# A change to a kernel

A Trainium2 kernel in raw Bass. Each change is traced through the code before it is run; then its result is given, and at the end why.

## The inputs

From the reference program:

~~~python
D_MODEL = 1024
BATCH = 1
SEQ = 512
DEPTH = 1
CHUNK = 64
BAND_CHUNKS = 9
ATTN_HEADS = 8
HEAD_DIM = 64
ATTN_WIDTH = ATTN_HEADS * HEAD_DIM
POOL_WINDOWS = (2, 4, 8, 16)
POOL_GROUPS = len(POOL_WINDOWS)
POOL_WIDTH = D_MODEL // 2
POOL_GROUP_DIM = POOL_WIDTH // POOL_GROUPS
MAX_REL_DIST = 256
N_REL = 2 * MAX_REL_DIST + 1
D_FF = 2816
CONV_WIDTH = 3
N_BRANCH = 2
IN_WIDTH = 3 * ATTN_WIDTH + POOL_WIDTH + N_BRANCH * D_MODEL
EPS = 1e-6
D_MIX = D_MODEL
D_PLE = 256
DA = D_MIX // 2
HA = 4
DA_V = DA // HA
DA_QK = DA_V // 2
DB = D_MIX - DA
HB = 16
DB_H = DB // HB
D_IN = 3 * DA + 3 * DB
GRID_W = 64
WIN_R = 8
WIN_C = 16
Q_COLS = 16
K_COLS = 32
ROPE_THETA = 10000.0
Q_BLOCK = 128
NEG = -1e30
N_GROUPS = 4
EXPERTS_PER_GROUP = 8
N_EXPERTS = N_GROUPS * EXPERTS_PER_GROUP
TOP_K = 2
D_EXPERT = 512
MOE_BLOCK = 128
_drawn_inputs = setup_inputs
def setup_inputs(seed=0):
    out = dict(first_inputs(seed))
    for name, value in second_inputs(seed + 1).items():
        if name != "x":
            out[name + "_2"] = value
    return out
def setup_inputs(seed=0):
    import zlib
    import numpy as np
    out = dict(_drawn_inputs(seed))
    spreads = {}
    factors = {'b_gate': 7.363,
     'rel_bias': 3.162,
     'conv_b': 3.314,
     'g_mix_2': 3.873,
     'g_qa_2': 4.955,
     'g_ka_2': 4.646,
     'lam_q1_2': 3.019,
     'g_sub_2': 5.012,
     'g_qb_2': 8.0,
     'g_kb_2': 8.0,
     'rpb_2': 5.716,
     'g_ffn_2': 3.219,
     'g_plg_2': 32.985,
     'g_ple_2': 35.725}
    for name, (base, spread) in spreads.items():
        noise = np.random.default_rng([zlib.crc32(name.encode()), seed]).standard_normal(out[name].shape)
        drawn = base * np.exp(spread * noise) if base else spread * noise
        out[name] = __import__('jax').numpy.asarray(drawn.astype(out[name].dtype))
    for name, factor in factors.items():
        out[name] = (out[name] * factor).astype(out[name].dtype)
    return out
~~~

## The kernel

This version passes the check below. Parts that the changes do not touch are left out, as marked.

~~~python
import itertools
from collections import deque
from contextlib import ExitStack
import numpy as np
import concourse.bass as bass
from concourse import mybir
F32 = mybir.dt.float32
F32R = mybir.dt.float32r
I32 = mybir.dt.int32
ACT = mybir.ActivationFunctionType
ALU = mybir.AluOpType
AX = mybir.AxisListType.X
NTOK, D = 512, 1024
TT, KD = 4, 8
UNIT = 2048
NS = 4
NSPLIT = 3
M_SZ = 47168
SPLIT0 = NS * UNIT
HT0 = SPLIT0 + NSPLIT * 2 * UNIT
R0 = HT0 + 8192
A0 = 14336
NATILE = 6
NS_MOE = 7
# ... lines 25 to 31 stand in the diff
EPS = 1e-6
NEG = -1e30
LAM0 = 0.8 - 0.6 * float(np.exp(0.0))
KB = [0, 8, 24, 32]
COLS = {}
_o = 0
for _n, _w in (("b_gate", 16), ("pool_scale", 4), ("conv_w", 132), ("conv_b", 44), ("g_sub", 1), ("g_qb", 1),
               ("g_kb", 1)):
    COLS[_n] = (_o, _w)
    _o += _w
NCOLS = _o
ROWS = {}
_o = 0
for _n, _w in (("qa", 64), ("ka", 64), ("lq1", 64), ("lk1", 64), ("lq2", 64), ("lk2", 64)):
    ROWS[_n] = (_o, _w)
    _o += _w
NROWS = _o
BIG = {"mix_post": 0, "ffn_post": 1024, "ple": 2048}
for _i, _n in enumerate(("mix_pre", "ffn_pre", "mix2", "ffn2", "plg")):
    BIG[_n] = 3072 + NROWS + 1024 * _i
CST = {}
_o = 0
for _n, _w in (("ident", 128), ("eps", 1), ("tri", 128), ("ones", 128), ("iota", 64), ("thr", 8), ("cnt", 64),
               ("cos", 128), ("sin", 128)):
    CST[_n] = (_o, _w)
    _o += _w
NCST, NFIRST = _o, 129
def ffn_order():
    steps = [([0, 1, 2], [0, 1])]
    for n in range(1, 5):
        steps.append(([2 * n + 1, 2 * n + 2], [2 * n, 2 * n + 1] if n < 4 else [8]))
    steps.append(([], [9, 10]))
    return steps
OUT2 = (0, 2, 1, 3)
def unit_order():
# ... lines 67 to 75 left out
    keys += [("out2", i) for i in OUT2]
    ndense = len(keys)
    keys.append(("ple", 0))
    for p in range(NPAIR + 1):
        if p < NPAIR:
# ... lines 81 to 103 left out
        ins.then_inc(self.sem, 1)
        self.n += 1
def build(nc, x_d, wd, w1_d, w3_d, w2_d, cols_d, rows_d, cst_d, wr_d, wpg_d, pT_d, tb_d, nb_d, out_d):
    with ExitStack() as ctx:
        def sb(name, shape, dt=F32):
            return ctx.enter_context(nc.sbuf_tensor(name, shape, dt))
        def sem(name):
            return ctx.enter_context(nc.semaphore(name))
        X = sb("X", [128, TT, D])
        cols = sb("cols", [128, NCOLS])
        rows = sb("rows", [128, NROWS])
        rowb = sb("rowb", [128, D])
        cst = sb("cst", [128, NCST])
        wr = sb("wr", [128, KD, 36])
        wpg = sb("wpg", [128, 4, 128])
        st = sb("st", [128, 1536])
        nex_i = sb("nex_i", [1, 1], I32)
        with ExitStack() as s:
            junk = s.enter_context(nc.sbuf_tensor("junk", [128, 2, D], mybir.dt.bfloat16))
        spare = sb("spare", [128, D + 16])
        def overlay(name, o, *shape, dt=F32R):
            with ExitStack() as s:
                if o:
                    s.enter_context(nc.sbuf_tensor(name + "_before", [128, o], F32))
                return s.enter_context(nc.sbuf_tensor(name, [128, *shape], dt))
        HTH, HTL = overlay("HTH", HT0, KD, NTOK), overlay("HTL", HT0 + 4096, KD, NTOK)
        w_hi = [overlay(f"w_hi{i}", SPLIT0 + 2 * UNIT * i, UNIT) for i in range(NSPLIT)]
        w_lo = [overlay(f"w_lo{i}", SPLIT0 + 2 * UNIT * i + UNIT, UNIT) for i in range(NSPLIT)]
        w_hi.append(overlay("w_hi3", R0, UNIT))
        w_lo.append(overlay("w_lo3", R0 + 6144, UNIT))
        AH, AL = overlay("AH", R0, NATILE, NTOK), overlay("AL", R0 + NATILE * NTOK, NATILE, NTOK)
# ... lines 135 to 144 stand in the diff
        YBH, YBL = overlay("YBH", R0 + 6144, 4, NTOK + 16), overlay("YBL", R0 + 10304, 4, NTOK)
        M = sb("M", [128, M_SZ])
        bank = [ctx.enter_context(nc.psum_tensor(f"bank{i}", [128, 512], F32)) for i in range(8)]
        def col(name, i=0, n=1):
            o = COLS[name][0]
            return cols[:, o + i:o + i + n]
        def row(name):
            o, w = ROWS[name]
            return rows[:, o:o + w]
        def con(name):
            o, w = CST[name]
            return cst[:, o:o + w]
        ident = con("ident")
        iota = con("iota")
        def mem(o, *shape):
            n = int(np.prod(shape))
            assert o + n <= M_SZ, (o, shape)
            v = M[:, o:o + n]
            if len(shape) == 2:
                v = v.rearrange("p (a b) -> p a b", a=shape[0])
            if len(shape) == 3:
                v = v.rearrange("p (a b c) -> p a b c", a=shape[0], b=shape[1])
            return v
        def region(o, *shape):
            return mem(R0 + o, *shape)
        def area(o, *shape):
            return mem(A0 + o, *shape)
        o_st = [0]
        def stat(n=1):
            a = st[:, o_st[0]:o_st[0] + n]
            o_st[0] += n
# ... lines 176 to 179 left out
        w_ready = [sem(f"w_ready{i}") for i in range(ROUTE_SLOT + 1)]
# ... lines 181 to 204 left out
        m_s, m_sw, m_yh = sem("m_s"), sem("m_sw"), sem("m_yh")
        pl_row, pl_sum, pl_sqrt, d_pn, d_xs = (sem(n) for n in ("pl_row", "pl_sum", "pl_sqrt", "d_pn", "d_xs"))
        d_ple = [sem(f"d_ple{t}") for t in range(TT)]
        ple_d = nc.dram_tensor("ple_raw", (NTOK, D), F32).ap()
        xs_d = nc.dram_tensor("xs_parts", (2, 128, TT, D), F32).ap()
# ... lines 210 to 351 left out
            if i >= 3 and (i - 3) % 4 == 0:
                ps.put(("no", (i - 3) // 4), [6 + (i - 3) // 4 % 2], counted=False)
            if 2 <= i <= len(NBR) + 1:
                for half in range(2):
                    ps.put(("nt", i - 2, half), [NBR_BANKS["nt"][i - 2][half] if i < 4 else next(nt_turn)])
        out2_banks = [1, 2, 6, 0, 5, 3, 4, 7]
        for t in range(TT):
            for h in range(2):
                ps.put(("o2", t, h), [out2_banks[2 * t + h]])
        for t in range(TT):
            for h in range(2):
                ps.put(("n", 3, t, h), [out2_banks[2 * t + h]])
        ROUTE_AT = iter(out2_banks * 2)
        for t in range(TT):
            ps.put(("rl", t), [next(ROUTE_AT)])
        for key in ("rlt", ("pl", 0, 0), ("pl", 0, 1), ("pl", 1, 0), ("pl", 1, 1), "rk", ("pl", 2, 0)):
            ps.put(key, [next(ROUTE_AT)])
        def steps_of(p, n):
            return [[("up", 1, p, 0), ("up", 1, p, 1)], [("up", 3, p, 0), ("up", 3, p, 1)],
                    [("down", p - 1, 0), ("down", p - 1, 1)] if p else []][n]
        def scatter(k, *pieces):
            return [("sc", k, n // 2, n % 2) for n in pieces if k >= 0]
        LEFT = range(5, 8)
        MOE = [("one_hot", 0)] + [("gx", 0, kp) for kp in range(4)]
        for i in range(NPAIR // 2):
            p, g = 2 * i, i + 1
            def gather(*kps):
                return [("gx", g, kp) for kp in kps if g < NPAIR // 2]
            turned = [("gs", 2 * g), ("gs", 2 * g + 1)] if g < NPAIR // 2 else []
            nxt = [("one_hot", g + 1)] if g + 1 < NPAIR // 2 else []
            if i == 0:
                MOE += steps_of(0, 0) + steps_of(0, 1) + [("gs", 0), ("gs", 1), ("one_hot", 1), ("tu", 0)]
# ... lines 384 to 394 stand in the diff
            if what == "gx" and at[0] == 0:
                ps.put((what, *at), [next(ROUTE_AT)])
            elif what == "sc0":
                ps.put(("sc", 8, *at))
            elif what in ("gx", "gs", "tu", "sc") and not (what == "sc" and at[0] == 8 and 2 * at[1] + at[2] in LEFT):
                ps.put((what, *at))
            if what == "up" and at[2] == 0:
                ps.put((f"h{at[0]}", at[1]))
            if what == "down" and at[1] == 0:
                ps.put(("y2", at[0], 0))
                ps.put(("y2", at[0], 1))
        END = [("n", 0), ("a", 0), ("n", 1), ("b", 0), ("n", 2), ("a", 1), ("b", 1), ("c0", 0), ("c0", 1), ("a", 2), ("n", 3), ("c1", 0),
               ("c1", 1), ("b", 2), ("c0", 2), ("c1", 2), ("a", 3), ("b", 3), ("c0", 3), ("c1", 3)]
        END_N, END_PG = ((0, 1), (3, 0), (1, 4), (3, 0)), (2, 5, 6, 7)
        OUT = [(n, t, 0, 512) for n in range(2) for t in range(TT)][:-1] + [(1, 3, 0, 256), (1, 3, 256, 256)]
        sc8 = [ps.at["sc", 8, t, h][0] for t in range(TT) for h in range(2)]
        for what, t in END:
            if what == "n":
                for h in range(2):
                    ps.put(("n", 4, t, h), [sc8[END_N[t][h]]])
            elif what == "a":
                ps.put(("pg", 0, t, 0), [sc8[END_PG[t]]])
        for i, (n, t, o, w) in enumerate(OUT[TT:]):
            ps.put(("pg", n, t, o), [sc8[i]])
        def claim(e, key):
            b, _, emptied = ps.at[key]
            if emptied:
                e.wait_ge(out_of[b], emptied)
            return bank[b], full[b]
        def filled(e, key):
            b, n, _ = ps.at[key]
            e.wait_ge(full[b], n + 1)
            return bank[b], out_of[b]
        def held(key):
            b = ps.at[key][0]
            return bank[b], out_of[b]
        def fills_of(key):
            return full[ps.at[key][0]]
        def taken(e, key):
            b, _, n = ps.at[key]
            e.wait_ge(out_of[b], n + 1)
        keys, NDENSE = unit_order()
        unit = {key: n for n, key in enumerate(keys)}
        dense_at = {key: n for n, key in enumerate(k for k in keys if k[0] != "e")}
        slots = [M[:, i * UNIT:(i + 1) * UNIT] for i in range(NS_MOE)]
        slots += [area(o, UNIT) for o in (20480, 13312, 24576, 13312 + UNIT, 13312 + 2 * UNIT, 30784, 28736, 11264)]
        def source(key):
            if key[0] != "e":
                return wd[dense_at[key], :, :]
            _, w, e, kh = key
            return {1: w1_d, 2: w2_d, 3: w3_d}[w][e, kh, :, :]
        A_TWO, TWO = unit["ap", 1], unit["in2", 9]
        rounds = [0] * (ROUTE_SLOT + 1)
        slot_of, slot_round, slot_after, last_in = {}, {}, {}, {}
        for n in range(NDENSE):
            b = n if n < NS else (n - TWO) % 2 if n >= TWO else (2, 3, 1, 0)[(n - A_TWO) % 4] if n >= A_TWO else n % 2
            slot_of[n], slot_round[n], slot_after[n] = b, rounds[b], last_in.get(b)
# ... lines 452 to 459 stand in the diff
            while open_slots and to_place:
                n = to_place.popleft()
                slot_of[n], slot_after[n] = open_slots.popleft()
                slot_round[n] = rounds[slot_of[n]]
                rounds[slot_of[n]] += 1
        def leave(key):
            n = unit[key]
            if slot_of[n] not in ONCE:
                open_slots.append((slot_of[n], n))
            place()
        place()
        def units_of(what, at):
            w, p, kh = at if what == "up" else (2, *at)
            return [("e", w, 2 * p + s, kh) for s in range(2)]
        leave(("ple", 0))
        for what, *at in MOE:
            if what in ("up", "down"):
                for key in units_of(what, at):
                    leave(key)
        assert len(slot_of) == len(keys)
        read_by, nused = {}, 0
        for hp, i in enumerate((0, 3, 5, 6)):
            read_by["in", i] = ("k", hp)
        read_by["in", 1] = read_by["in", 2] = ("v", 3)
        read_by["in", 4], read_by["in", 7] = ("u", 1), ("u", 3)
        for i in range(4):
            read_by["ap", i], read_by["ga", i], read_by["gb", i] = ("y", i, 1, 1), ("g", i, 0, 1), ("g", i, 1, 1)
        read_by["wo", 1], read_by["wo", 2], read_by["wo", 3] = ("wo", 3, 0), ("wo", 3, 1), ("wo", 3, 1)
        for s, (us, ds) in enumerate(FFN):
            for u in us:
                read_by["uv", u], read_by["ug", u] = ("uv", 2 * u + 1), ("ug", 2 * u + 1)
# ... lines 491 to 496 left out
        read_by["out2", 0], read_by["out2", 2] = ("o2a", 3, 0), ("o2a", 3, 1)
        read_by["out2", 1], read_by["out2", 3] = ("o2", 3, 0), ("o2", 3, 1)
# ... lines 499 to 501 left out
        for what, *at in MOE:
# ... lines 503 to 511 left out
            else:
                b, n, _ = ps.at[by]
                e.wait_ge(full[b], n + 1)
        def unit_ready(e, n):
            e.wait_ge(w_ready[slot_of[n]], 16 * (slot_round[n] + 1))
        SPLIT_BUF = [n % NSPLIT for n in range(69)] + [0, 2, 0, 3]
        plg_split = {unit["plg", i]: i for i in range(4)}
        def split_index(n):
            return n if n < NDENSE else NDENSE + plg_split[n]
        def split_bufs(n):
            if n < NDENSE:
                return w_hi[SPLIT_BUF[n]], w_lo[SPLIT_BUF[n]]
            return PH[plg_split[n]], PL[slot_of[n]]
        def split_act(e, n):
            hi, _ = split_bufs(n)
            unit_ready(e, n)
            e.activation(hi[:, :], slots[slot_of[n]], ACT.Copy).then_inc(split_hi_done, 1)
        def split_dve(e, n):
            hi, lo = split_bufs(n)
            e.wait_ge(split_hi_done, split_index(n) + 1)
            e.tensor_tensor(lo[:, :], slots[slot_of[n]], hi[:, :], ALU.subtract).then_inc(split_lo_done, 1)
        def next_split_act(e, key):
            unit_read(e, key)
            split_act(e, unit[key] + NSPLIT)
        def next_split_dve(e, key):
            split_dve(e, unit[key] + NSPLIT)
        def split_ready(e, key):
            e.wait_ge(split_lo_done, split_index(unit[key]) + 1)
        def parts(key, k):
            hi, lo = split_bufs(unit[key])
            return (v[:, :].rearrange("p (k n) -> p k n", k=k) for v in (hi, lo))
        FACC = region(6144, 4, 1024)
# ... lines 544 to 550 stand in the diff
        NORM_ST = [[[stat(), stat(), stat()] for _ in range(TT)] for _ in range(5)]
        eps = con("eps")
        def norm_xs(R, t):
            return NORM_XS[R][t % len(NORM_XS[R])]
        def ht_place(t, h):
            return slice(None), slice(4 * h, 4 * h + 4), slice(t * 128, (t + 1) * 128)
        def load_gain(e, R):
            o = BIG[GAIN_OF[R]]
            e.dma_start(GAIN[R][:, :], rows_d[:, o:o + D].to_broadcast([128, D])).then_inc(d_gain if R else d_gain_first, 16)
        def norm_act(e, R, t, s):
            ss, sq, r = NORM_ST[R][t]
            if s == 0:
                if R == 0:
                    e.wait_ge(d_x[t], 16)
                    e.wait_ge(d_ident, 16)
                if R == 4:
                    taken(e, ("sc", 8, t, 0))
                    taken(e, ("sc", 8, t, 1))
                if R in (1, 2):
                    e.wait_ge(xadd, 4 * (R - 1) + t + 1)
                if R == 3:
                    taken(e, ("o2", t, 0))
                    taken(e, ("o2", t, 1))
                act_own.mark(e.activation(junk[:, 0, :], X[:, t, :], ACT.Square, accum_out=ss))
                e.wait_ge(act_own.sem, act_own.n)
                e.activation(sq, ss, ACT.Sqrt, scale=1.0 / D, bias=eps).then_inc(n_sqrt, 1)
            if s == 3 and R != 3:
                for h in range(2):
                    b, _ = filled(e, ("n", R, t, h))
                    e.activation(HTH[ht_place(t, h)], b[:, :].rearrange("p (k n) -> p k n", k=4), ACT.Copy).then_inc(n_hi, 1)
            if s == 3 and R == 3:
                b, empties = filled(e, ("n", 3, t, 0))
                e.activation(XNT[ht_place(t, 0)], b[:, :].rearrange("p (k n) -> p k n", k=4), ACT.Copy).then_inc(empties, 1)
# ... lines 584 to 603 left out
        def keep_act(e, t):
            e.wait_ge(n_scaled, 4 * 3 + t + 1)
            filled(e, ("o2a", 3, 1))
            e.activation(XSH[:, t, :], norm_xs(3, t), ACT.Copy).then_inc(n_keep_hi, 1)
# ... lines 608 to 630 left out
        def res_act(e, Q, t, s):
            ss2, m1, sq, r = RES_ST[Q][t]
            if s == 0 and Q == 0:
# ... lines 634 to 637 left out
                act_own.mark(e.activation(m1, ss2[:, 1:2], ACT.Identity, scale=1.0 / D, bias=eps))
                e.wait_ge(act_own.sem, act_own.n)
                e.activation(sq, ss2[:, 0:1], ACT.Sqrt, scale=1.0 / D, bias=m1).then_inc(r_sqrt, 1)
            if s == 0 and Q == 1:
# ... lines 642 to 645 left out
                e.activation(sq, ss2[:, 0:1], ACT.Sqrt, scale=1.0 / D, bias=eps).then_inc(r_sqrt, 1)
# ... lines 647 to 740 left out
        def evac_act(e, dst, key, scale=None):
            b, empties = filled(e, key)
            e.activation(dst, b[:, :], ACT.Copy, **({} if scale is None else {"scale": scale})).then_inc(empties, 1)
        def evac_dve(e, dst, key, scale=None):
            b, empties = filled(e, key)
            if scale is None:
                e.tensor_copy(dst, b[:, :]).then_inc(empties, 1)
            else:
                e.tensor_scalar(dst, b[:, :], scale, None, ALU.mult).then_inc(empties, 1)
# ... lines 750 to 769 left out
        def load_row(e, name):
            o = BIG[name]
            e.dma_start(rowb[:, :], rows_d[:, o:o + D].to_broadcast([128, D])).then_inc(d_rowb, 16)
        def first_loads_pool(e):
# ... lines 774 to 782 left out
            e.dma_start(PL_GAIN, rows_d[:, o:o + D].to_broadcast([128, D])).then_inc(d_pT, 16)
# ... lines 784 to 910 left out
        SC = [mem(2 * UNIT + 512 * i, 512) for i in range(2)]
        P_BUF = [mem(2 * UNIT + 1024 + 512 * i, 512) for i in range(3)]
        PT_BUF = [mem(2 * UNIT + 2560 + 512 * i, 512) for i in range(3)]
# ... lines 914 to 976 left out
        def att_act(e):
            e.wait_ge(split_lo_done, NS)
            for i in range(len(ATT) + 3):
                if i < len(ATT):
# ... lines 981 to 985 left out
                    e.activation(P_BUF[i % 3][:, 0:nk], SC[i % 2][:, 0:nk], ACT.Exp, scale=-1.0, bias=nm,
                                 accum_out=rs).then_inc(a_exp, 1)
                if 2 <= i <= len(ATT) + 1:
# ... lines 989 to 993 left out
                    e.activation(PT_BUF[j % 3][:, 0:nk], b[:, 0:nk], ACT.Copy).then_inc(empties, 1)
                if i in YA_AT:
                    hp = YA_AT[i]
                    e.wait_ge(a_pv, 8 * hp + 8)
                    e.activation(ya[0][hp], held(("ao", hp))[0][:, :], ACT.Copy).then_inc(ya_hi, 1)
# ... lines 999 to 1004 left out
                if i in MIX_AT:
                    g = MIX_AT[i]
                    b, _ = filled(e, ("mix", g))
                    e.activation(yb[0][g], b[:, :], ACT.Copy, scale=col("pool_scale", g)).then_inc(mix_hi, 1)
# ... lines 1009 to 1045 left out
        def att_pool(e):
# ... lines 1047 to 1052 left out
            for g in range(4):
# ... lines 1054 to 1058 left out
                for s in range(g + 1):
                    d, nxt = 1 << s, SUMS[s % 2]
                    lo += d
                    pool_own.mark(e.tensor_tensor(nxt[:, lo:528], cur[:, lo:528], cur[:, lo - d:528 - d], ALU.add))
                    e.wait_ge(pool_own.sem, pool_own.n)
                    cur = nxt
# ... lines 1065 to 1098 left out
        def gate_act(e):
# ... lines 1100 to 1104 left out
            for i in range(4):
                if i:
                    next_split_act(e, ("ap", i))
                for q, name in enumerate(("ga", "gb")):
# ... lines 1109 to 1119 left out
                    if i == 3 and q == 0:
                        filled(e, ("y", 3, 1, 1))
                        for n in range(4):
                            e.wait_ge(mixed, n + 1)
                            e.activation(MIXH[:, n, :], MT[:, n, :], ACT.Copy).then_inc(mt_hi, 1)
            for n in range(4, 8):
                e.wait_ge(mixed, n + 1)
                filled(e, ("g", 3, 1, 1))
                e.activation(HTH[:, n, :], MT[:, n, :], ACT.Copy).then_inc(mt_hi, 1)
# ... lines 1129 to 1270 left out
        def conv_act(e, key, z, n):
            b, _ = filled(e, key)
            e.activation(z, b[:, :], ACT.Identity, bias=col("conv_b", n), scale=col("conv_w", 88 + n)).then_inc(f_c1, 1)
# ... lines 1274 to 1290 left out
        def high_act(e, n):
# ... lines 1292 to 1294 left out
            e.activation(AH[:, n % NATILE, :], ZG[n % 4], ACT.Copy).then_inc(f_hi, 1)
# ... lines 1296 to 1372 left out
        SPL = [SPLIT0 + 2 * UNIT * i for i in range(3)]
# ... lines 1374 to 1419 left out
        def qk_act(e):
            for G in (0, 1, None):
                u = 4 if G is None else 2 * G
                next_split_act(e, ("in2", u))
                for n in range(TT + 1):
# ... lines 1425 to 1432 left out
                    if n and G is not None:
# ... lines 1434 to 1436 left out
                        e.activation(sq, ss, ACT.Sqrt, scale=1.0 / 64, bias=eps).then_inc(h_sqrt, 1)
# ... lines 1438 to 1440 left out
        def qk_turn_act(e, x):
# ... lines 1442 to 1446 left out
            scale = (0.125, 1.0, gq, col("g_kb"))[G]
            e.activation(dst[:, :, t * 128:(t + 1) * 128], b[:, :].rearrange("p (k n) -> p k n", k=4), ACT.Copy,
                         scale=scale).then_inc(empties, 1)
# ... lines 1450 to 1527 left out
        def woven_act(e, key):
# ... lines 1529 to 1539 left out
            e.activation(qb_place(G, t), b[:, :], ACT.Copy).then_inc(empties, 1)
# ... lines 1541 to 1546 left out
        def vb_act(e, key):
            for dst, src, last, empties in vb_parts(e, key):
                a = e.activation(dst, src, ACT.Copy)
# ... lines 1550 to 1562 left out
        def qb_root_act(e, G):
            ss, sq, r = QB_ST[G - 2]
            e.wait_ge(h_ms, 4 * G + 4)
            e.activation(sq, ss, ACT.Sqrt, scale=1.0 / 32, bias=eps).then_inc(h_sqrt, 1)
# ... lines 1567 to 1576 left out
        WT = [mem(3 * UNIT + 1024, 512), mem(3 * UNIT + 1536, 512), wpg[:, :, :].rearrange("p a b -> p (a b)")]
        E1 = [mem(2 * UNIT + 512 * i, 512) for i in range(3)]
        E2 = [mem(2 * UNIT + 1536 + 512 * i, 512) for i in range(3)]
        QM = [region(2048 * i, 4, 512) for i in range(2)]
        NB = [mem(SPL[2], 4, 3, 256), mem(2 * UNIT, 4, 3, 256)]
# ... lines 1582 to 1652 left out
        def oa_root_act(e, hs):
# ... lines 1654 to 1656 left out
            e.activation(sd[:, at], ss[:, at], ACT.Sqrt, scale=1.0 / 128, bias=eps).then_inc(o_sqrt, 1)
# ... lines 1658 to 1668 left out
        def oa_hi_act(e, h):
# ... lines 1670 to 1673 left out
            e.activation(HTH[:, h, :], b[:, :], ACT.Copy, scale=gs_).then_inc(o_hi, 1)
# ... lines 1675 to 1780 left out
        N_P = [rowb[:, :].rearrange("p (a b) -> p a b", a=4), region(5120, 4, 256), mem(3 * UNIT + 1024, 4, 256)]
        N_PT = [spare[:, 0:D].rearrange("p (a b) -> p a b", a=8), region(10240, 8, 128)]
# ... lines 1783 to 1813 left out
        def nbr_pe(e):
            for i in range(len(NBR) + 3):
# ... lines 1816 to 1827 left out
                for t, h, low in O2A_PARTS.get(i, ()):
                    if low:
                        split_ready(e, ("out2", 2 * h))
                        gemm_rows_part(e, ("out2", 2 * h), t, held(("o2a", t, h))[0], 1).then_inc(fills_of(("o2a", t, h)), 1)
                    else:
# ... lines 1833 to 1835 left out
                        high_ready(e, ("out2", 2 * h))
                        gemm_rows_part(e, ("out2", 2 * h), t, claim(e, ("o2a", t, h))[0], 0)
# ... lines 1838 to 1862 left out
        def nbr_exp_act(e, i):
# ... lines 1864 to 1866 left out
            for g in range(4):
                taken(e, ("ns", i, g // 2))
                e.activation(N_P[i % 3][:, g, :], N_SC[i % 2][:, g, :], ACT.Exp, scale=-1.0, bias=nm[:, g:g + 1],
                             accum_out=rs[:, g:g + 1]).then_inc(n_exp, 1)
        def nbr_act(e):
            taken(e, ("do", 3))
            for i in range(len(NBR) + 3):
# ... lines 1874 to 1879 left out
                if i >= 3 and NBR[i - 3][1] == 3:
                    hg = NBR[i - 3][0]
                    e.wait_ge(n_pv, i - 2)
                    for jj in range(4):
                        b, _ = held(("no", hg))
                        e.activation(catR[0][:, 4 + hg, :, 16 * jj:16 * jj + 16],
                                     b[:, jj * 128:(jj + 1) * 128].rearrange("p (r c) -> p r c", c=16),
                                     ACT.Copy).then_inc(no_hi, 1)
                if 2 <= i <= len(NBR) + 1:
# ... lines 1889 to 1891 left out
                    for half in range(2):
                        b, empties = filled(e, ("nt", j, half))
                        e.activation(N_PT[j % 2][:, 4 * half:4 * half + 4, :], b[:, :].rearrange("p (g q) -> p g q", g=4),
                                     ACT.Copy).then_inc(empties, 1)
                if i in O2_SPLIT:
# ... lines 1897 to 1902 left out
                    split_act(e, unit["out2", O2_SPLIT[i]])
# ... lines 1904 to 1916 left out
        def nbr_dve(e):
            for i in range(len(NBR) + 3):
# ... lines 1919 to 1933 left out
                if i - 1 in O2_SPLIT:
                    split_dve(e, unit["out2", O2_SPLIT[i - 1]])
# ... lines 1936 to 1946 left out
        def out2_pe(e):
            for hg in range(3):
                taken(e, ("no", hg))
            for h in range(2):
                split_ready(e, ("out2", 2 * h + 1))
                gemm3_rows(e, ("out2", 2 * h + 1), 4, 0, claim(e, ("o2", 0, h))[0], range(3))
            taken(e, ("no", 3))
            for t in range(TT):
                for h in range(2):
                    b, fills = claim(e, ("o2", t, h)) if t else (bank[ps.at["o2", 0, h][0]], fills_of(("o2", 0, h)))
                    gemm3_rows(e, ("out2", 2 * h + 1), 4, t, b, range(4) if t else [3]).then_inc(fills, 1)
# ... lines 1958 to 1989 left out
        def out2_pool(e):
# ... lines 1991 to 1998 left out
            e.dma_start(rowb[:, :], rows_d[:, o:o + D].to_broadcast([128, D])).then_inc(d_rowb, 16)
            for i, x in enumerate((XSH, XSL)):
                e.dma_start(xs_d[i], x[:, :, :].bitcast(F32)).then_inc(d_xs, 16)
        def expert_loads(e):
            ahead = range(NDENSE + 1, NDENSE + 1 + NAHEAD)
            rank = {"free": 0, "nbr": 2, "out2": 3, "logits": 4}
            for n in sorted(ahead, key=lambda n: rank.get(slot_after[n], 1)) + list(range(NDENSE + 1 + NAHEAD, len(keys))):
                before = slot_after[n]
                if before == "nbr":
# ... lines 2008 to 2010 left out
                elif before == "out2":
                    filled(e, ("o2", 3, 1))
                elif before == "logits":
                    filled(e, ("rl", TT - 1))
                elif before == "free":
# ... lines 2016 to 2021 left out
        rt_at = [area(26624, 1600), 0]
# ... lines 2023 to 2046 left out
        def ple_loads(e):
            filled(e, ("h3", NPAIR - 1))
# ... lines 2049 to 2075 left out
        def route_act(e):
            for t in range(TT):
                b, empties = filled(e, ("rl", t))
                e.activation(LT[0:36, t * 128:(t + 1) * 128], b[0:36, 0:128], ACT.Copy).then_inc(empties, 1)
# ... lines 2080 to 2170 left out
        XET = [area(22528 + 2048 * i, 8, 256) for i in range(2)]
        Sw = area(9216, 4, 4 * C)
        SG = [area(19456 + 512 * i, 512) for i in range(2)]
        HD = [area(28736 + 512 * i, 512) for i in range(2)]
        hT = [area(29760 + 512 * i, 512) for i in range(2)]
        WC = [stat() for _ in range(NPAIR)]
        STAGE = [area(19456, 1024), area(10240, 1024), LT]
        PN = area(22528, 4, 1024)
# ... lines 2179 to 2183 left out
        def sc_done(e, p):
            filled(e, ("sc", scat_of[p], 3, 1))
        def moe_pe(e):
            for what, *at in MOE:
# ... lines 2188 to 2198 left out
                if what == "tu":
                    p, = at
                    b, fills = claim(e, ("tu", p))
# ... lines 2202 to 2209 left out
                if what == "sc0":
# ... lines 2211 to 2234 left out
                unit_ready(e, unit[key])
            for k in range(4):
                for s, key in enumerate(ks):
                    m = e.matmul(b[64 * s:64 * s + 64, :], Xe[:, 4 * kh + k, o + C * s:o + C * s + C],
                                 unit_w(key, 4)[:, k, :], start=(kh == 0 and k == 0), stop=(kh == 1 and k == 3))
            m.then_inc(fills if kh else w_used, 1)
        def down_pe(e, p, kh):
            if kh == 0:
                for h in range(2):
                    claim(e, ("y2", p, h))
                taken(e, ("tu", p))
            ks = units_of("down", (p, kh))
            for key in ks:
                unit_ready(e, unit[key])
            for k, h in [(0, 0), (1, 0), (0, 1), (1, 1)] if (p, kh) == (NPAIR - 1, 1) else [(0, 0), (0, 1), (1, 0), (1, 1)]:
                b = bank[ps.at["y2", p, h][0]]
                for s, key in enumerate(ks):
                    kk = 2 * kh + k
                    m = e.matmul(b[64 * s:64 * s + 64, :], hT[p % 2][:, kk * 128 + 64 * s:kk * 128 + 64 * s + 64],
                                 unit_w(key, 2)[:, k, h * 512:(h + 1) * 512], start=(kk == 0), stop=(kk == 3))
                if kh == 1 and k == 1:
                    m.then_inc(fills_of(("y2", p, h)), 1)
            if kh == 0:
                m.then_inc(w_used, 1)
        def scatter_pe(e, i, t, h):
            if (t, h) == (0, 0):
                for p in SCAT[i]:
                    taken(e, ("gs", p))
                    for hh in range(2):
                        taken(e, ("y2", p, hh))
            left = i == 8 and 2 * t + h in LEFT
# ... lines 2266 to 2278 stand in the diff
                e.wait_ge(d_pT, 48)
            early = (t, h) in PL_AT.values()
            if t == h == 0:
                e.wait_ge(d_pT, 64)
            w = unit_w(("ple", 0), 2)
            b, fills = claim(e, ("pl", t, h))
            for k in range(2):
                m = e.matmul(b[:, :], (pT_early if early else pT)[k][:, t * 128:(t + 1) * 128], w[:, k, h * 512:(h + 1) * 512], start=(k == 0), stop=(k == 1))
            m.then_inc(fills, 1)
        def ple_act(e, t, h):
            b, empties = filled(e, ("pl", t, h))
            if t == h == 0:
                filled(e, ("o2", 3, 1))
            if t == 1 and h == 0:
                for n in range(TT):
                    filled(e, ("rl", n))
            at = TT * h + t
            e.wait_ge(act_own.sem, act_own.n)
            act_own.mark(e.activation(junk[:, 0, 0:512], b[:, :], ACT.Square, accum_out=PL_ST[0][:, at:at + 1]))
            e.activation(STAGE[t][:, h * 512:(h + 1) * 512], b[:, :], ACT.Copy).then_inc(empties, 1)
        def ple_dve(e, t):
            e.wait_ge(d_rowb, 48)
            w = 512 * (2 if t < 2 else 1)
            for h in range(w // 512):
                taken(e, ("pl", t, h))
            e.tensor_tensor(STAGE[t][:, 0:w], STAGE[t][:, 0:w], rowb[:, 0:w], ALU.mult).then_inc(pl_row, 1)
            if t == 2:
                ss, sq, r = PL_ST
                e.tensor_tensor(ss[:, 0:TT], ss[:, 0:TT], ss[:, TT:2 * TT], ALU.add).then_inc(pl_sum, 1)
        def ple_pool(e, t):
            e.wait_ge(pl_row, t + 1)
            w = 512 * (2 if t < 2 else 1)
            e.dma_start(ple_d[t * 128:(t + 1) * 128, 0:w], STAGE[t][:, 0:w]).then_inc(d_ple[t], 16)
        def moe_act(e):
            for what, *at in MOE:
                if what == "gx":
                    g, kp = at
                    b, empties = filled(e, ("gx", g, kp))
                    if g >= 2:
                        filled(e, ("h3", 2 * g - 3))
                    e.activation(XET[g % 2][:, 2 * kp:2 * kp + 2, :].rearrange("p k n -> p (k n)"), b[:, :],
                                 ACT.Copy).then_inc(empties, 1)
                if what == "up" and at[0] == 1 and at[2] == 1:
                    p = at[1]
                    b, empties = filled(e, ("h1", p))
                    if p >= 2:
                        taken(e, ("h3", p - 2))
                    else:
                        e.wait_ge(d_ple[0], 16)
                    e.activation(SG[p % 2], b[:, :], ACT.Silu).then_inc(empties, 1)
                    if p == NPAIR - 1:
                        act_own.mark(e.activation(one, one, ACT.Sqrt))
# ... lines 2331 to 2341 stand in the diff
                    one_hot_dve(e, *at)
                    if at[0] == 0:
                        weights_dve(e)
                        rounds_dve(e)
                        for t in range(3):
                            ple_dve(e, t)
                if what == "gs":
                    p, = at
                    b, empties = filled(e, ("gs", p))
                    if p == 0:
                        e.wait_ge(d_ple[1], 16)
                    e.tensor_reduce(WC[p], b[:, :], AX, ALU.add)
                    if p >= 6:
                        sc_done(e, p - 6)
                    e.tensor_scalar(ST[p % 6][:, :], b[:, :], 0.0, None, ALU.is_gt).then_inc(empties, 1)
                if what == "up" and at[0] == 3 and at[2] == 1:
                    p = at[1]
                    taken(e, ("h1", p))
                    b, empties = filled(e, ("h3", p))
                    if p >= 2:
                        filled(e, ("tu", p - 2))
                    e.tensor_tensor(HD[p % 2], SG[p % 2], b[:, :], ALU.mult).then_inc(empties, 1)
                if what == "tu":
                    p, = at
                    b, empties = filled(e, ("tu", p))
                    if p >= 2:
                        filled(e, ("y2", p - 2, 1))
                    e.tensor_copy(hT[p % 2], b[:, :]).then_inc(empties, 1)
                if what == "down" and at[1] == 1:
                    p = at[0]
                    for h in range(2):
# ... lines 2373 to 2379 stand in the diff
        def scatter_dve(e, i, t, h):
            dst = X[:, t, h * 512:(h + 1) * 512]
            b, empties = filled(e, ("sc", i, t, h))
            last = i - 2 if i == 8 and 2 * t + h in LEFT else i - 1
            taken(e, ("sc", last, t, h) if i else ("o2", t, h))
            e.tensor_tensor(dst, b[:, :], dst, ALU.add).then_inc(empties, 1)
        def one_hot_dve(e, g):
            if g == 0:
                e.wait_ge(rt_done, 1)
            else:
                filled(e, ("gx", g - 1, 3))
                e.wait_ge(m_sw, g)
            for t in range(TT):
                a = e.tensor_tensor(by_expert(S, t), iota.unsqueeze(1).to_broadcast([128, 4, C]),
                                    RK[:, t, 4 * g:4 * g + 4].unsqueeze(2).to_broadcast([128, 4, C]), ALU.is_equal)
            a.then_inc(m_s, 1)
        def moe_pool(e):
            for what, *at in MOE:
                if what == "one_hot":
                    g, = at
                    e.wait_ge(m_s, g + 1)
                    if g == 0:
                        e.wait_ge(rt_w32, 1)
                    else:
                        filled(e, ("gs", 2 * g - 1))
                    for t in range(TT):
                        a = e.tensor_tensor(by_expert(Sw, t), by_expert(S, t),
                                            W32[:, t, 4 * g:4 * g + 4].unsqueeze(2).to_broadcast([128, 4, C]), ALU.mult)
                    a.then_inc(m_sw, 1)
                    if g == 0:
                        for t in range(3):
                            ple_pool(e, t)
                        load_gain(e, 4)
        TMP = [area(o, 512) for o in (19456, 19968, 28224)]
# ... lines 2414 to 2449 left out
        def embed_root_act(e):
            ss, sq, r = PL_ST
            e.wait_ge(pl_sum, 1)
            e.activation(sq, ss[:, 0:TT], ACT.Sqrt, scale=1.0 / D, bias=eps).then_inc(pl_sqrt, 1)
        def end_act(e):
# ... lines 2455 to 2468 left out
            for i, (n, t, o, w) in enumerate(OUT):
# ... lines 2470 to 2473 left out
                e.activation(TMP[i % 3][:, 0:w], b[:, 0:w], ACT.Sigmoid, scale=NORM_ST[4][t][2]).then_inc(empties, 1)
        def end_dve(e):
# ... lines 2476 to 2478 left out
            def gains(t):
# ... lines 2480 to 2485 left out
                for cut in cuts:
                    e.tensor_tensor(norm_xs(4, t)[:, cut], X[:, t, cut], rowb[:, cut], ALU.mult).then_inc(n_gained, 2 // len(cuts))
# ... lines 2488 to 2599 left out
        overflow(nc, sem, nex_i, (w1_d, w3_d, w2_d), [wd[dense_at["plg", n], :, :] for n in range(4)], mem, area, X, xs_d, (XSH, XSL), OS,
                 RK, W32, PN, PL_ST[2], rowb, junk, NORM_ST[4], eps, iota, bank, ident, out_d, out_landed)
        out_landed(nc.sync)
def overflow(nc, sem, nex_i, w_d, gate_d, mem, area, X, xs_d, XS, S, RK, W32, PN, pn_r, gain, junk, norm_st, eps, iota, bank, ident, out_d,
             out_landed):
    wA, wB, wC = (mem(4096 * i, 4096) for i in range(3))
    sg, hd, Y, SwT = area(10240, 512), area(10752, 512), area(11264, 1024), area(12288, 512)
    hT, Sw, Xe = area(12800, 4, C), area(13056, 4, C), area(19456, 8, C)
    oh, pr = area(20224, 32), area(20256, 4, 32)
    rc, wc, cnt, rnd = area(20384, 4), area(20388, 4), area(20392, 1), area(20393, 1)
# ... lines 2610 to 2623 left out
    def round_dve(e):
# ... lines 2625 to 2645 left out
        for h in range(2):
            e.wait_ge(o_second, h + 1)
            e.tensor_copy(Y[0:C, h * 512:(h + 1) * 512], bank[5 + h][0:C, :]).then_inc(o_y, 1)
# ... lines 2649 to 2653 left out
    def round_act(e):
        e.wait_ge(o_gath, 1)
        for k in range(KD):
            e.activation(Xe[:, k, :], bank[0][:, k * C:(k + 1) * C], ACT.Copy)
        e.wait_ge(o_gath, 2)
        e.activation(SwT[0:C, :], bank[1][0:C, :], ACT.Copy).then_inc(o_xe, 1)
        e.wait_ge(o_hid, 1)
        e.activation(sg[0:C, :], bank[2][0:C, :], ACT.Silu).then_inc(o_silu, 1)
    def round_pe(e):
# ... lines 2663 to 2689 left out
        for i, (t, h) in enumerate(PLACES):
            if i:
                e.wait_ge(o_add, i)
            e.matmul(bank[7][:, :], SwT[0:C, t * 128:(t + 1) * 128], Y[0:C, h * 512:(h + 1) * 512], start=True,
                     stop=True).then_inc(o_scat, 1)
    def again():
        w = [mem(UNIT * n, 4, 512) for n in range(4)]
        HT, xn, tmp = area(0, 8, 512), area(4096, 4, 1024), area(10240, 512)
# ... lines 2698 to 2701 left out
        with nc.Block() as block:
# ... lines 2703 to 2711 left out
            def _(e):
                for t in range(TT):
# ... lines 2714 to 2716 left out
                    e.activation(sq, ss, ACT.Sqrt, scale=1.0 / D, bias=eps).then_inc(a_sqrt, 1)
# ... lines 2718 to 2884 left out
def kernel(**inputs):
# ... lines 2886 to 2893 left out
    out = nc.dram_tensor("out_0", (NTOK, D), F32, kind="ExternalOutput").ap()
    build(nc, *args, out)
    r = run_bass_kernel_spmd(nc, [arrays], core_ids=[0])
    return r.results[0]["out_0"].reshape(1, NTOK, D)
~~~

## The check

Each version is built for the chip and then run in the instruction-level simulator with its race detector on. The run must end, and the outputs must be finite and agree with the reference within bounds. A version can fail by a data race, a semaphore race, a deadlock, NaN or inf, wrong values, a read of memory that it has not written, or a refusal by the build. The simulator fills memory that was never written with NaN and refuses most reads of bytes that still belong to an earlier tile.

## Change 1, to the kernel above

~~~diff
--- before.py
+++ after.py
@@ -25,7 +25,7 @@
 NS_ONCE = 5
 SPARE_SLOT = NS_MOE + NS_ONCE
 FIRST_SLOT, ROUTE_SLOT = SPARE_SLOT + 1, SPARE_SLOT + 2
-ONCE = (*range(NS_MOE + 1, SPARE_SLOT), FIRST_SLOT, ROUTE_SLOT)
+ONCE = (*range(NS_MOE + 1, SPARE_SLOT - 1), FIRST_SLOT, ROUTE_SLOT)
 NE = 32
 NPAIR = NE // 2
 C = 64
@@ -135,10 +135,11 @@
         XSH, XSL = overlay("XSH", A0, TT, D), overlay("XSL", A0 + 4096, TT, D)
         S = overlay("S", A0 + 8192, TT, 4 * C)
         ST = [overlay(f"ST{i}", A0 + 10240 + 512 * i, NTOK) for i in range(6)]
-        YH, YL = ([overlay(f"{n}{i}", A0 + 13312 + o + 2048 * i, D) for i in range(3)] for n, o in (("YH", 0), ("YL", 1024)))
+        YH, YL = ([overlay(f"{n}{i}", A0 + 13312 + o + 2048 * i, D) for i in range(2)] for n, o in (("YH", 0), ("YL", 1024)))
         PH = [overlay(f"PH{i}", A0 + o, UNIT) for i, o in enumerate((0, 2048, 4096, 28736))]
         PL = {i: overlay(f"PL{i}", UNIT * i, UNIT) for i in range(NS_MOE)}
         PL[NS_MOE], PL[SPARE_SLOT] = overlay("PL_low", A0 + 20480, UNIT), overlay("PL_spare", A0 + 30784, UNIT)
+        PL[SPARE_SLOT - 1] = overlay("PL_tenth", A0 + 17408, UNIT)
         OS = overlay("OS", A0 + 19968, TT, C)
         YAH, YAL = overlay("YAH", R0, 4, NTOK), overlay("YAL", R0 + 8256, 4, NTOK)
         MIXH, MIXL = overlay("MIXH", R0 + 6144, 4, NTOK), overlay("MIXL", R0 + 2048, 4, NTOK)
@@ -384,11 +385,15 @@
                 MOE += steps_of(1, 0) + steps_of(1, 1) + gather(0, 1) + steps_of(1, 2) + gather(2, 3) + turned
                 MOE += [("tu", 1)] + nxt
                 continue
-            MOE += steps_of(p, 0) + steps_of(p, 1) + gather(0) + scatter(i - 2, 5, 6)
-            MOE += steps_of(p, 2) + scatter(i - 2, 7) + gather(1) + [("tu", p)]
-            MOE += steps_of(p + 1, 0) + steps_of(p + 1, 1) + scatter(i - 1, 0, 1) + gather(2)
-            MOE += steps_of(p + 1, 2) + gather(3) + scatter(i - 1, 2, 3, 4) + turned + [("tu", p + 1)] + nxt
-        MOE += scatter(6, 5, 6, 7) + scatter(7, *range(5)) + steps_of(NPAIR, 2) + [("sc0", n // 2, n % 2) for n in LEFT] + scatter(8, *range(8))
+            MOE += steps_of(p, 0) + steps_of(p, 1) + gather(0) + steps_of(p, 2) + gather(1) + [("tu", p)]
+            if p + 1 == NPAIR - 1:
+                break
+            MOE += steps_of(p + 1, 0) + steps_of(p + 1, 1) + scatter(i - 1, *range(6)) + gather(2) + scatter(i - 1, 6, 7)
+            MOE += steps_of(p + 1, 2) + gather(3) + turned + [("tu", p + 1)] + nxt
+        last_up, last_down, end_down = steps_of(NPAIR - 1, 0) + steps_of(NPAIR - 1, 1), steps_of(NPAIR - 1, 2), steps_of(NPAIR, 2)
+        MOE += last_up[:1] + scatter(6, 0) + last_up[1:2] + scatter(6, 1) + last_up[2:3] + scatter(6, 2, 3) + last_up[3:]
+        MOE += scatter(6, 4) + last_down[:1] + scatter(6, 5) + [("tu", NPAIR - 1)] + last_down[1:] + scatter(6, 6, 7)
+        MOE += end_down[:1] + scatter(7, *range(5)) + end_down[1:] + [("sc0", n // 2, n % 2) for n in LEFT] + scatter(8, *range(8))
         SCAT = [[2 * i, 2 * i + 1] for i in range(7)] + [[14], [15]]
         scat_of = {p: k for k, pairs in enumerate(SCAT) for p in pairs}
         for what, *at in MOE:
@@ -452,8 +457,8 @@
             rounds[b] += 1
             last_in[b] = n
         open_slots = deque([(SPARE_SLOT, "free")] + [(slot_of[n], n) for n in (NDENSE - 2, NDENSE - 1)]
-                           + [(2, "nbr"), (3, "nbr"), (6, "nbr"), (7, "out2"), (4, "out2"), (FIRST_SLOT, "free"), (5, "out2")]
-                           + [(9, "nbr"), (11, "nbr"), (10, "out2"), (8, "out2"), (ROUTE_SLOT, "logits")])
+                           + [(2, "nbr"), (3, "nbr"), (6, "nbr"), (11, "nbr"), (7, "out2"), (4, "out2"), (FIRST_SLOT, "free"), (5, "out2")]
+                           + [(9, "nbr"), (10, "out2"), (8, "out2"), (ROUTE_SLOT, "logits")])
         NAHEAD = len(open_slots) - 1
         to_place = deque(range(NDENSE, len(keys)))
         def place():
@@ -544,7 +549,7 @@
         XNT = area(8192, 8, 512)
         NORM_XS = ([region(8256 + 1024 * i, 1024) for i in range(4)], [region(1024 * i, 1024) for i in range(2)],
                    [FACC[:, t, :] for t in range(TT)], [*(region(o, 1024) for o in (5120, 8192, 9216)), rowb[:, :]],
-                   [area(15360 + 1024 * i, 1024) for i in range(3)])
+                   [area(o, 1024) for o in (15360, 16384, 19456)])
         GAIN = (region(4096, 1024), region(4096, 1024), region(12288, 1024), region(12288, 1024), rowb)
         GAIN_OF = ("mix_pre", "ffn_pre", "mix2", "ffn2", "plg")
         NORM_N = (0, 4, 8, None, 12)
@@ -2266,13 +2271,13 @@
             b, fills = (bank[ps.at["sc", 8, t, h][0]], fills_of(("sc", 8, t, h))) if left else claim(e, ("sc", i, t, h))
             for p in SCAT[i]:
                 for q, Y in enumerate((YH, YL)):
-                    m = e.matmul(b[:, :], ST[p % 6][:, t * 128:(t + 1) * 128], Y[p % 3][:, h * 512:(h + 1) * 512],
+                    m = e.matmul(b[:, :], ST[p % 6][:, t * 128:(t + 1) * 128], Y[(p + 1) % 2][:, h * 512:(h + 1) * 512],
                                  start=(p == SCAT[i][0] and q == 0 and not left), stop=(p == SCAT[i][-1] and q == 1))
             m.then_inc(fills, 1)
         def left_pe(e, t, h):
             b, _ = claim(e, ("sc", 8, t, h))
             for q, Y in enumerate((YH, YL)):
-                e.matmul(b[:, :], ST[14 % 6][:, t * 128:(t + 1) * 128], Y[14 % 3][:, h * 512:(h + 1) * 512], start=(q == 0), stop=False)
+                e.matmul(b[:, :], ST[14 % 6][:, t * 128:(t + 1) * 128], Y[(14 + 1) % 2][:, h * 512:(h + 1) * 512], start=(q == 0), stop=False)
         def ple_pe(e, t, h):
             if (t, h) == PL_AT[11]:
                 unit_ready(e, unit["ple", 0])
@@ -2331,11 +2336,11 @@
                 if what == "down" and at[1] == 1:
                     p = at[0]
                     taken(e, ("gs", p))
-                    if p >= 3:
-                        sc_done(e, p - 3)
+                    if p >= 2:
+                        sc_done(e, p - 2)
                     for h in range(2):
                         b, _ = filled(e, ("y2", p, h))
-                        e.activation(YH[p % 3][:, h * 512:(h + 1) * 512], b[:, :], ACT.Copy, scale=WC[p]).then_inc(m_yh, 1)
+                        e.activation(YH[(p + 1) % 2][:, h * 512:(h + 1) * 512], b[:, :], ACT.Copy, scale=WC[p]).then_inc(m_yh, 1)
         def moe_dve(e):
             for what, *at in MOE:
                 if what == "one_hot":
@@ -2373,7 +2378,7 @@
                         b, empties = held(("y2", p, h))
                         cut = slice(None), slice(h * 512, (h + 1) * 512)
                         e.wait_ge(m_yh, 2 * p + h + 1)
-                        e.scalar_tensor_tensor(out=YL[p % 3][cut], in0=b[:, :], scalar=WC[p], in1=YH[p % 3][cut], op0=ALU.mult,
+                        e.scalar_tensor_tensor(out=YL[(p + 1) % 2][cut], in0=b[:, :], scalar=WC[p], in1=YH[(p + 1) % 2][cut], op0=ALU.mult,
                                                op1=ALU.subtract).then_inc(empties, 1)
                 if what == "sc" and at[0] < 8:
                     scatter_dve(e, *at)
~~~

### Trace

1. The hunks in order, without judgement.
 - `ONCE` loses slot 11 (`SPARE_SLOT - 1`).
 - `YH`/`YL` go from three buffers to two. `PL[11]` is added at A0+17408.
 - The `MOE` order of up, down and scatter steps changes, so the PE, ACT and DVE programs and the `ps.put` order change.
 - `open_slots` moves `(11, "nbr")` ahead of slot 7, so the slots of the first expert units shift.
 - `NORM_XS[4]` moves its third row from 17408 to 19456.
 - Scatter and left matmuls index `Y[(p + 1) % 2]`.
 - `moe_act` waits on `sc_done(p - 2)` instead of `p - 3`. ACT and DVE write the new Y index.

2. Slot numbers. `NS_MOE` is 7, so `SPARE_SLOT` is 12, `FIRST_SLOT` 13 and `ROUTE_SLOT` 14. The area slots are 7 at 20480, 8 at 13312, 9 at 24576, 10 at 15360, 11 at 17408, 12 at 30784, 13 at 28736 and 14 at 11264, each 2048 wide. `ONCE` becomes 8, 9, 10, 13, 14. Y buffer 0 is slot 8's bytes and Y buffer 1 is slot 10's. Slot 11 no longer holds a Y, so putting it back into rotation is consistent. `PL` has an entry for every slot that can recur: 0 to 7, 11, 12. No lookup of a gate unit's slot fails.

3. Is the first Y write safe against the unit in its slot? For p = 0 the index is 1, which is slot 10. The ACT write follows `filled(e, ("y2", p, h))`, and the PE fills y2 of pair 0 after all of `steps_of(1, 0) + steps_of(1, 1)`. Slot 10's unit is the eleventh expert unit counted from 0 (step 6), an up unit of pair 1, already read. Matmuls complete in program order according to the Trainium skill's TensorE page, so this closes. For p = 1 the index is 0 (slot 8), written later still.

4. Does two-buffer reuse have its wait? Y of p replaces Y of p-2. `sc_done(p - 2)` waits for the last piece of that pair's scatter. For p = 2, the write is at `("down", 2, 1)`. In the i = 1 trip the order is ups of 3, `scatter(0, *range(6))`, gather, `scatter(0, 6, 7)`, then down 2, so the wait is satisfiable. For p = 13, `scat_of[11]` is 5, and scatter 5 runs in the i = 6 trip before down 13. For p = 14, the ACT write waits for scatter 6, whose pieces 6 and 7 stand after `last_down[1:]`. Could that stop? The PE does not wait for ACT between them unless a bank claim requires it. DVE waits for `m_yh` at down 14 before it can empty pieces 6 and 7, but ACT needs those only filled. Whether the claim of pieces 6 and 7 depends on a later emptying rests on the automatic bank choice, which is left out. This stays open and is not counted.

5. Does the moved `NORM_XS[4]` row meet another tile? 19456..20480 is `SG`, `STAGE[0]`, `TMP[0]` and `TMP[1]`. DVE reads `SG` in `HD = SG * h3` earlier on its own queue than `gains`. `TMP` is written by the `OUT` loop of `end_act`, after lines 2455-2468, which are left out. Whether they include every `norm_act` stage 3 (which waits for the transposes) is not visible. The rows at 15360 and 16384 hold Y of p = 14. DVE writes them after `filled` of a scatter 8 piece, and the PE read Y of 14 in scatter 7 and `left_pe` before that, so this part closes.

6. Now the placement. `open_slots` is consumed in order by units from `NDENSE`. Unit `NDENSE` is `("ple", 0)`, appended just after `ndense = len(keys)`, and takes slot 12. Expert units follow, pair by pair (`for p in range(NPAIR + 1)`), and a pair has 2 weights × 2 halves × 2 experts = 8 up units; pair 0 has no down before it.
 - Old slots of e0 to e8: d1, d2, 2, 3, 6, 7, 4, 13, 5, where d1 and d2 are the slots of the last two dense units.
 - New slots of e0 to e13: d1, d2, 2, 3, 6, 11, 7, 4, 13, 5, 9, 10, 8, 14.
 So slot 13 held e7, one of pair 0's own up units. It now holds e8, an up unit of pair 1, whatever the order inside a pair. Lines 81 to 103 are left out, but the pair loop and the count of eight fix this.

7. What else lives in slot 13's bytes, 28736..30784? `HD = [area(28736 + 512 * i, 512) ...]` gives HD[0] at 28736..29248 and HD[1] at 29248..29760. `hT` follows at 29760 and 30272. All four tiles lie inside slot 13.

8. Is HD[0] written before e8 is read? In `moe_dve`, at `("up", 3, 0, 1)`: `taken(e, ("h1", p))`, `filled(e, ("h3", p))`, and then `e.tensor_tensor(HD[p % 2], SG[p % 2], b[:, :], ALU.mult)`. For p = 0 no further wait is printed there. The trigger is h3 of pair 0, filled by the PE after `unit_ready` on pair 0's eight units, in slots d1, d2, 2, 3, 6, 11, 7, 4. Slot 13 is not among them.
 The `MOE` order is `steps_of(0, 0) + steps_of(0, 1) + [("gs", 0), ("gs", 1), ("one_hot", 1), ("tu", 0)]`, and only then `steps_of(1, 0)`. The PE turns HD[0] at `("tu", 0)`, and DVE copies the result to hT[0].

9. Is the load of e8 ordered with that write? The load is marked "free", rank 0, so it is issued first among the ahead loads. Its landing is announced on `w_ready[13]`. The printed wait on that is `unit_ready`, reached by the PE for e8 during pair 1's ups, after `("tu", 0)`. Before the change the same semaphore was waited for by the PE for e7 before it could fill h3 of pair 0, and that chain ordered load, read and HD write.
 Now DVE's write of HD[0] has no chain back to a wait on `w_ready[13]`. The Trainium skill's DMA page says completion is not FIFO per issuing engine and only the full semaphore count shows that data landed.
 The DMA write and the DVE write overlap on 28736..29248.

10. Even if the load lands early, as is likely, HD[0] replaces 512 of 2048 columns of e8 on every partition before the PE uses them for pair 1, so that expert's up product is wrong. The values stay finite, since HD is finite. hT[0] at 29760, written by DVE after `("tu", 0)`, adds a second overlap with the e8 bytes that pair 1's ups read.

11. Is slot 14 shifted too? e13 is in slot 14 before and after the change, and ST[2] over it is first written at gs 2, after pair 1's ups. Slot 5 moves from e8 to e9 and slots 7 and 4 stay within pair 0; these are plain slots. Those close.

12. Weighing. The firm fault is `FIRST_SLOT`, whose bytes are free of `HD` and `hT` only while pair 0's up matmuls run, now given to a pair 1 unit. It is present on every schedule. The DMA and DVE writes at pair 0, if unordered, come before any output comparison, so a run with the race detector on should stop there. Wrong values would follow if it did not. The open points of steps 4 and 5 come later. The forecast is failure by a data race.

Verdict before the run: it fails with a data race (chance of passing: 5 in 100).

### Result

The version failed with a data race.

~~~text
RaceCondition: Single-core race (core 0)
WRITE(M) without proper synchronization with prior op READ(M) which is PE instruction #4790, but this WRITE is only synchronized with PE instructions through #4785.
Prior Instruction I-11095 :  PE Matmult out=[dt.float32@bank7_set:[[512, 64], [1, 512]]] in=[dt.float32@M_set+44096:[[47168, 128], [1, 512]], dt.float32@M_set+37504:[[47168, 128], [1, 64]]] start_tensor_calc=False stop_tensor_calc=False tile_size=(128, 64) tile_position=(0, 0) 
Current Instruction I-4703 : DVE TensorCopy wait:S[full6]>=28 out=[dt.float32@M_set+44096:[[47168, 128], [1, 512]]] in=[dt.float32@bank6_set:[[512, 128], [1, 512]]]  update:S[out_of6]++1
~~~

## Trying a fix

Steps 6 and 10 found it. M+44096 is hT[0] (14336+29760) and column 1024 of slot 13; I-4703 writes it while PE #4790 reads e8 there, with pair 1's XET[0] columns at 37504. FIRST_SLOT must return to e7, pair 0's last up unit.

~~~diff
--- before.py
+++ after.py
@@ -458,5 +458,5 @@
             last_in[b] = n
         open_slots = deque([(SPARE_SLOT, "free")] + [(slot_of[n], n) for n in (NDENSE - 2, NDENSE - 1)]
-                           + [(2, "nbr"), (3, "nbr"), (6, "nbr"), (11, "nbr"), (7, "out2"), (4, "out2"), (FIRST_SLOT, "free"), (5, "out2")]
+                           + [(2, "nbr"), (3, "nbr"), (6, "nbr"), (11, "nbr"), (7, "out2"), (FIRST_SLOT, "free"), (4, "out2"), (5, "out2")]
                            + [(9, "nbr"), (10, "out2"), (8, "out2"), (ROUTE_SLOT, "logits")])
         NAHEAD = len(open_slots) - 1
~~~

With slot 13 holding e7, its reads precede the fill of h3 for pair 0, on which the writes of HD[0] and hT[0] depend. Slot 4 takes e8 and lies outside both tiles; the counts, NAHEAD and the reuse order of rotating slots stay. Slots 9, 10, 8 and 14 are untouched. The left-out bank choice behind the last scatters and the end_act lines around row 19456 could still hide a fault, so a pass is likely but not sure. Chance of passing: 77 in 100.

The patched version passed the check.

The run confirms the placement: with e7 back in slot 13 the race is gone and the two scatter buffers pass with the rest. The swap cures the fault, adds no wait and gives up no part of the change; slot 4's unit only moves from pair 0 to pair 1. No other printed place needs mending. No hunk was tested alone, and the patched version was not run on a chip.

## Why change 1 failed

The rule that decides the case comes from the code and the message: with the waits as written, a unit that lies under both `HD` and `hT` must have its last PE read done by the fill of h3 for pair 0. DVE's copy into `hT` waits for `("tu", 0)`, and the PE issues pair 1's ups after that. Before the change slot 13 held e7, so the wait on h3 covered its reads.

A chip would meet the fault too: by the code, once e8's early-issued load has landed, HD[0] overwrites its first 512 columns before pair 1 reads them.

The trace in hindsight. Steps 6 and 7 decided it. The reported pair is the one step 10 named only as "a second overlap". Step 12 is false in saying that a run "should stop there", at the load against HD[0]: it stopped at the hT[0] copy against a PE read. Step 9 looked only at the wait on `w_ready[13]`, with the load code partly left out. The run reached hT[0], with e8 already loaded, without reporting that pair, so for the detector it was ordered. The patched version lacks it: the PE's wait for e7 precedes h3. Step 5's list of tiles at 19456..20480 is incomplete: `OS` and, in `overflow`, `Xe`, `oh` and `pr`, among others, lie there too. The doubts of steps 4 and 5, over unseen banks and end code, concern lines the patched version keeps; they are settled for the simulator only.

To carry over. When a change alters the order of a placement list, recount which unit lands in every slot whose bytes are reused early, and check that its last read is ordered before the first write of each tile laid over them.
